# A change to a kernel

A Trainium2 kernel in raw Bass. Each change is traced through the code before it is run; then its result is given, and at the end why.

## The inputs

From the reference program:

~~~python
D_MODEL = 2048
BATCH = 1
SEQ = 512
DEPTH = 1
GLA_HEADS = 4
GLA_KEY_WIDTH = D_MODEL // 2
GLA_VAL_WIDTH = D_MODEL
GLA_DK = GLA_KEY_WIDTH // GLA_HEADS
GLA_DV = GLA_VAL_WIDTH // GLA_HEADS
GLA_GATE_RANK = 16
GLA_GATE_NORMALIZER = 16.0
GLA_CHUNK = 64
CONV_CHANNELS = D_MODEL
CONV_KERNEL = 31
PEER_HEADS = 8
PEER_N_KEYS = 128
PEER_N_EXPERTS = PEER_N_KEYS * PEER_N_KEYS
PEER_DKEY = 256
PEER_HALF = PEER_DKEY // 2
PEER_TOPK = 16
PEER_TOKEN_BLOCK = 128
EPS = 1e-6
IN_SIZES = (GLA_KEY_WIDTH, GLA_KEY_WIDTH, GLA_VAL_WIDTH, GLA_VAL_WIDTH,
            GLA_GATE_RANK, GLA_GATE_RANK, 2 * CONV_CHANNELS, D_MODEL, D_MODEL)
IN_WIDTH = 2 * GLA_KEY_WIDTH + 2 * GLA_VAL_WIDTH + 2 * GLA_GATE_RANK + 2 * CONV_CHANNELS + 2 * D_MODEL
kernel_name = "hybrid_gla_conformer_peer_encoder"
_drawn_inputs = setup_inputs
def setup_inputs(seed: int = 0) -> dict:
    key = jax.random.key(seed)
    ks = jax.random.split(key, 24)
    L, D = DEPTH, D_MODEL
    def nrm(k, shape, scale):
        return jax.random.normal(k, shape, jnp.float32) * scale
    return {
        "x": nrm(ks[0], (BATCH, SEQ, D), 1.0),
        "norm1_g": 1.0 + nrm(ks[1], (L, D), 0.02),
        "w_in": nrm(ks[2], (L, D, IN_WIDTH), D ** -0.5),
        "gla_gk_fwd_w": nrm(ks[3], (L, GLA_GATE_RANK, GLA_KEY_WIDTH), GLA_GATE_RANK ** -0.5),
        "gla_gk_fwd_b": nrm(ks[4], (L, GLA_KEY_WIDTH), 0.1),
        "gla_gk_bwd_w": nrm(ks[5], (L, GLA_GATE_RANK, GLA_KEY_WIDTH), GLA_GATE_RANK ** -0.5),
        "gla_gk_bwd_b": nrm(ks[6], (L, GLA_KEY_WIDTH), 0.1),
        "gla_onorm_g": 1.0 + nrm(ks[7], (L, GLA_HEADS, GLA_DV), 0.02),
        "gla_w_o": nrm(ks[8], (L, GLA_VAL_WIDTH, D), GLA_VAL_WIDTH ** -0.5),
        "conv_w": nrm(ks[9], (L, CONV_KERNEL, CONV_CHANNELS), CONV_KERNEL ** -0.5),
        "conv_b": nrm(ks[10], (L, CONV_CHANNELS), 0.01),
        "conv_ln_g": 1.0 + nrm(ks[11], (L, CONV_CHANNELS), 0.02),
        "conv_ln_b": nrm(ks[12], (L, CONV_CHANNELS), 0.01),
        "conv_w_pw2": nrm(ks[13], (L, CONV_CHANNELS, D), CONV_CHANNELS ** -0.5),
        "w_out": nrm(ks[14], (L, D, D), D ** -0.5),
        "norm2_g": 1.0 + nrm(ks[15], (L, D), 0.02),
        "peer_w_q": nrm(ks[16], (L, D, PEER_HEADS * PEER_DKEY), D ** -0.5),
        "peer_keys": nrm(ks[17], (L, PEER_HEADS, 2, PEER_N_KEYS, PEER_HALF), PEER_HALF ** -0.5),
        "peer_u": nrm(ks[18], (L, PEER_N_EXPERTS, D), D ** -0.5),
        "peer_v": nrm(ks[19], (L, PEER_N_EXPERTS, D), PEER_HEADS ** -0.5),
        "final_norm_g": 1.0 + nrm(ks[20], (D,), 0.02),
    }
def setup_inputs(seed=0):
    import zlib
    import numpy as np
    out = dict(_drawn_inputs(seed))
    spreads = {}
    factors = {'gla_gk_fwd_b': 3.084,
     'gla_gk_bwd_b': 3.06,
     'gla_onorm_g': 46.358,
     'conv_b': 4.042,
     'conv_ln_g': 40.974,
     'conv_ln_b': 80.518,
     'final_norm_g': 23.715,
     'norm2_g': 15.858}
    for name, (base, spread) in spreads.items():
        noise = np.random.default_rng([zlib.crc32(name.encode()), seed]).standard_normal(out[name].shape)
        drawn = base * np.exp(spread * noise) if base else spread * noise
        out[name] = __import__('jax').numpy.asarray(drawn.astype(out[name].dtype))
    for name, factor in factors.items():
        out[name] = (out[name] * factor).astype(out[name].dtype)
    return out
~~~

## The kernel

This version passes the check below. Parts that the changes do not touch are left out, as marked.

~~~python
import concourse.bass as bass
from concourse import mybir
from contextlib import ExitStack
import numpy as np
P = 128
F32 = mybir.dt.float32
U32 = mybir.dt.uint32
I32 = mybir.dt.int32
ALU = mybir.AluOpType
ACT = mybir.ActivationFunctionType
AX = mybir.AxisListType
D = 2048
T = 512
KT = D // P
# ... lines 15 to 23 left out
PH = 8
NK = 128
TOP = 16
# ... lines 27 to 34 left out
T1 = T - P
# ... lines 36 to 39 left out
TN = T1 - PAD
# ... lines 41 to 52 left out
SB_MA1 = SB_OG1 + 32
SB_MA1_LAST = SB_MA1 + 36
SB_GB1 = SB_MA1_LAST + 8
SB_PW1 = SB_GB1 + 16
SB_OUT1 = SB_PW1 + 16
SB_WQ1 = SB_OUT1 + 16
SB_MA2 = SB_WQ1 + 2 * PH
SB_MB2 = SB_MA2 + 32
SB_OUT2 = SB_MB2 + 32
SB_WQ2 = SB_OUT2 + 16
# ... lines 63 to 69 stand in the diff
IT_AT = (2, 5)
X1_AT = 80
GB_AT = 79
XC_AT, SQUARE_AT = 84, 85
RSTD_AT, ROOT_AT, RECIP_AT = 89, 89, 90
SCALE1_AT, SILU1_AT = 91, 91
PW_AT = 95
SCALE2_AT, SILU2_AT = 96, 97
RES1_AT = (103, 105, 107, 109)
# ... lines 79 to 91 stand in the diff
GATE_OUT_AT = 12
SCORES_AT = 13
SUMS_AT, ROOTS_AT, SCALE_AT = 9, 12, 14
QUERY_FROM, QUERY_STEP = 4, 4
class Chain:
    def __init__(self, eng, sem):
        self.eng, self.sem, self.n = eng, sem, 0
    def enter(self):
        self.start = self.n
    def leave(self):
        self.wait()
        self.eng.sem_inc(self.sem, self.start - self.n)
# ... lines 104 to 112 left out
def hold(eng, sem, value, passed):
    eng.wait_ge(sem, value)
    eng.sem_inc(passed, 1)
def hybrid_block(nc, x, x_t, col_rows, w_in, w_v, w_ga, w_gb, w_gk, gk_f_w, gk_b_w, onorm_g, w_o, w_oq, w_pw2, w_pwq, w_out, norm2_g, w_q,
# ... lines 117 to 120 left out
    with ctx:
        def sb(name, shape, dt=F32):
            return ctx.enter_context(nc.sbuf_tensor(name, shape, dt))
        def sem(name):
            return ctx.enter_context(nc.semaphore(name))
        def view(t, off, *shape):
            n = 1
            for s in shape:
                n *= s
            a = t[:, off:off + n]
            if len(shape) == 2:
                a = a.rearrange("p (a b) -> p a b", b=shape[1])
            elif len(shape) == 3:
                a = a.rearrange("p (a b c) -> p a b c", b=shape[1], c=shape[2])
            return a
        arena_h = sb("arena_h", [P, KT * T])
# ... lines 137 to 154 stand in the diff
        x2 = view(arena_o, 0, KT, T)
        cv = view(arena_c, 0, KT, T)
        h2 = view(arena_c, 0, KT, T)
        sq_x = view(arena_c, 0, KT, T)
        rstd_x = view(arena_c, SG, T)
        wgk = view(arena_c, SG + T, KT, 32 + RANK)
        o_ = [0]
        def take(*shape):
            n = 1
            for d in shape:
# ... lines 165 to 187 left out
        gbc_o = take(D)
        gkw = take(DK)
        glow = take(T)
        assert o_[0] <= SG, o_[0]
        sig0 = view(arena_c, RU, 2, 2, GL)
        upad0 = view(arena_c, RU + 600, 2, P + 2 * PAD)
        sigm0 = view(arena_c, RU + 1024, 2, 512)
        tmp0 = view(arena_c, RU + 4096, 512)
        mg0 = view(arena_c, RU + 6144, 4, 512)
        rstd0 = view(arena_c, RU + 1792, P)
        root0 = view(arena_c, RU + 1920, P)
        mgT0 = view(arena_c, RU + 2048, KT, P)
        sq0 = view(arena_c, RU + 4096, KT, P)
        junk0 = view(arena_c, RU + 6144, KT, P)
        s_0 = cv[:, :, P:2 * P].rearrange("p (c h) n -> p c h n", h=PH)
        u_keep = gate_all[:, 16:31, :].rearrange("p u k -> p (u k)").rearrange("p (t r) -> p t r", r=PAD)
        u_next = idx_all[:, 16:31, :].rearrange("p u k -> p (u k)").rearrange("p (t r) -> p t r", r=PAD).bitcast(F32)
        upad1 = view(arena_c, SG, 2, T1 + 2 * PAD)
        sig1 = view(arena_c, SG + 828, 2, T1)
        sigm1 = view(arena_c, SG + 1596, 2, P)
        sqr1 = view(arena_c, SG, 2, T1)
        rstd1 = view(arena_c, SG + 768, T1)
        tmp1 = view(arena_c, SG + 1200, 2, P)
        sgb1 = view(arena_c, MG, KT, P)
        mgT1 = hT[:, :, 0:P]
        qh1 = view(arena_c, SG + 1596, 2, P)
        s_1 = view(arena_c, MG, 2, PH, NK)
        sigm2 = view(arena_c, SG + 1200, 2, T2)
        mgT2 = hT[:, :, 0:T2]
        h2T2 = view(arena_h, 2 * D, KT, T2)
        gbc2_2 = view(arena_h, D, D)
        junk2 = view(arena_h, 0, KT, P)
# ... lines 220 to 230 stand in the diff
        def topk_work(at, n, **more):
            w, o = {}, at
            for name, shape, kind in (
                    ("vals", (2 * n, TOP), F32), ("s_rep0", (NK,), F32), ("s_rep1", (NK,), F32),
                    ("best", (n, TOP), F32),
                    ("pa", (n, TOP), F32), ("pb", (n, TOP), F32), ("ia", (n, TOP), F32), ("ib", (n, TOP), F32),
                    ("idxf", (2 * n, TOP), F32), ("ee", (n, TOP), F32), ("es", (n,), F32),
                    ("idx_u", (2 * n, TOP), U32), ("pos_u", (n, TOP), U32), ("pos_a", (n, TOP), U32),
                    ("pos_b", (n, TOP), U32)):
                w[name] = view(arena_c, o, *shape)
                if kind == U32:
                    w[name] = w[name].bitcast(U32)
# ... lines 243 to 246 left out
        work_00, end = topk_work(MG + 1280, 1, cand=view(arena_c, MG + 768, TOP * TOP),
                                 cand2=view(arena_c, MG + 1024, TOP * TOP),
                                 onehot=view(arena_c, MG + 1792, 1, TOP, TOP))
        assert end <= MG + 1792
        REST = PH - 1
        def spare(t, off, *shape):
            n = int(np.prod(shape))
            a = cv[:, 8 + t, 2 * P + off:2 * P + off + n]
            return a.rearrange("p (a b) -> p a b", b=shape[1]) if len(shape) == 2 else a
        half = REST * TOP
        work_0 = dict(vals=spare(0, 0, 2 * REST, TOP), s_rep=(spare(1, 0, NK), spare(1, NK, NK)),
# ... lines 258 to 260 left out
                      idx_u=spare(6, 0, 2 * REST, TOP).bitcast(U32), pos_u=spare(7, 0, REST, TOP).bitcast(U32),
                      pos_a=spare(7, half, REST, TOP).bitcast(U32),
                      pos_b=view(arena_c, MG + 256, REST, TOP).bitcast(U32),
                      cand=work_00["cand"], cand2=work_00["cand2"],
                      onehot=cv[:, 0:REST, 2 * P:4 * P].rearrange("p h (a b) -> p h a b", b=TOP))
        work_1, end = topk_work(SG, 1, cand=view(arena_c, SG + 600, TOP * TOP),
                                cand2=view(arena_c, SG + 856, TOP * TOP),
                                onehot=view(arena_c, SG + 856, 1, TOP, TOP))
        assert end <= SG + 600
        work_2, end = topk_work(SG, NB2, cand=view(arena_c, MG + 512, TOP * TOP),
                                cand2=view(arena_c, MG + 768, TOP * TOP),
# ... lines 272 to 285 stand in the diff
        act_g2 = view(arena_h, 2 * D + 544, 2, TOP)
        act_w2 = view(arena_h, 2 * D + 576, 2, TOP)
        gbc_f = view(arena_h, 3 * D, D)
        sq_f = view(arena_c, MG + 2048, KT, P)
        y_last = view(arena_h, 0, D)
        ps = [ctx.enter_context(nc.psum_tensor(f"bank{n}", [P, 512], F32)) for n in range(8)]
        const_step = sem("const_step")
        consts = sem("consts")
        x_in = [sem(f"x_in{b}") for b in range(NB)]
        cols_in = sem("cols_in")
# ... lines 296 to 347 left out
        ln0, ln1 = ({what: sem(f"ln{n}_{what}")
                     for what in ("sum", "xc", "sq", "ms", "root", "scaled", "act")}
                    for n in range(2))
        ln0["added"] = sem("ln0_added")
# ... lines 352 to 362 left out
        n2_h = sem("n2_h")
        n2_tr = sem("n2_tr")
        n2_ev = sem("n2_ev")
        keys_in = sem("keys_in")
        pq_mm = sem("pq_mm")
        pq_ev = sem("pq_ev")
        s_mm = sem("s_mm")
        s_ev = sem("s_ev")
        sm_in = sem("sm_in")
# ... lines 372 to 378 stand in the diff
        w_ready = sem("w_ready")
        diag1_ready = sem("diag1_ready")
        mix1_free = sem("mix1_free")
        idx2_ready = sem("idx2_ready")
        uv_ready = [sem(f"uv_ready{s}") for s in range(SLOTS)]
        dotted2 = sem("dotted2")
        uv_used = sem("uv_used")
        act2_done = sem("act2_done")
        diag_ready = sem("diag_ready")
# ... lines 388 to 407 left out
        def _(sp):
# ... lines 409 to 463 left out
            for half in range(2):
                part = slice(half * (D // 2), (half + 1) * (D // 2))
                sp.wait_ge(fin_y, NB + half)
                sp.dma_start(out_d[NB - 1][:, part], y_last[:, part]).then_inc(out_done, 16)
            sp.wait_ge(out_done, 16 * (NB + 1))
        @block.gpsimd
        def _(pool):
            G = nc.gpsimd
            G.memset(ident[:], 0.0).then_inc(const_step, 1)
# ... lines 473 to 479 stand in the diff
                            pattern=[[1, P]], channel_multiplier=-1).then_inc(consts, 1)
            G.memset(reset, 1.0).then_inc(const_step, 1)
            pool.wait_ge(const_step, 3)
            G.memset(reset.rearrange("p (c t) -> p c t", t=P)[:, :, 0:1], 0.0).then_inc(consts, 1)
            G.iota(iota_i[:], pattern=[[1, TOP]], base=0, channel_multiplier=0).then_inc(const_step, 1)
            pool.wait_ge(const_step, 4)
            G.tensor_copy(iota16[:], iota_i[:]).then_inc(consts, 1)
            for U in range(2 * PH):
                pool.wait_ge(idx_ready, U + 1)
# ... lines 489 to 500 stand in the diff
                with pool.Fori(0, PH // 2) as i:
                    for m in range(2):
                        hold(pool, idx_sem, i * 2 + (idx_first + m + 1), pool_passed)
                        for k in range(TOP):
                            n = m * TOP + k
                            at = bass.IndirectOffsetOnAxis(ap=idx[:, m, k:k + 1], axis=0)
                            hold(pool, uv_used, i * 2 * TOP + (first + n + 1), pool_passed)
                            s = n % SLOTS
                            pool.indirect_dma_start(out=uv_row[s], out_offset=None, in_=uv_tab, in_offset=at)\
                                .then_inc(uv_ready[s], 16)
            pair_gathers(idx_ready, idx_cur, 2 * PH, 0)
            pair_gathers(idx2_ready, idx_cur2, 0, PH * TOP)
        @block.scalar
        def _(act):
# ... lines 515 to 517 left out
            for c in range(4):
                act.wait_ge(x_in[c], 16)
                A(sq_x[:, 4 * c:4 * c + 2, :], hT[:, 4 * c:4 * c + 2, :], ACT.Square).then_inc(n1_sq, 1)
            act.wait_ge(n1_ms, 1)
            A(rstd_x, rstd_x, ACT.Sqrt).then_inc(n1_root, 1)
            act.dma_start(gbc_o, onorm_g.rearrange("a h e -> a (h e)").broadcast_to([P, D])).then_inc(gbc_in, 16)
# ... lines 524 to 580 left out
            act.dma_start(gbc2, norm2_g.broadcast_to([P, D])).then_inc(gbc_in, 16)
# ... lines 582 to 592 left out
            for g in range(4):
                act.wait_ge(ln0["xc"], g + 1)
                A(sq0[:, 4 * g:4 * g + 4, :], cv[:, 4 * g:4 * g + 4, 0:P], ACT.Square).then_inc(ln0["sq"], 1)
            group_gate0(0)
            act.wait_ge(ln0["ms"], 1)
            A(root0, rstd0, ACT.Sqrt).then_inc(ln0["root"], 1)
            def ln_out(ln, t, lo, hi):
                A(cv[:, t, lo:hi], cv[:, t, lo:hi], ACT.Silu, bias=cols[:, t, R_LB:R_LB + 1],
                  scale=cols[:, t, R_LG:R_LG + 1]).then_inc(ln["act"], 1)
            for t in range(KT):
                act.wait_ge(ln0["scaled"], t // 4 + 1)
                ln_out(ln0, t, 0, P)
# ... lines 605 to 641 left out
            def expert(U, k, dots=dotted, ahead=0):
                one = slice(k, k + 1)
                act.wait_ge(dots, U * TOP + (k + 1 + ahead))
                A(act_g[:, one], act_u[:, one], ACT.Gelu).then_inc(act_done, 1)
                act.wait_ge(act_done, U * TOP + (k + 1))
                A(act_w[:, one], act_g[:, one], ACT.Copy, scale=gate_all[:, bass.ds(U, 1), k]).then_inc(w_ready, 1)
            for h in range(PH):
# ... lines 649 to 652 left out
                for n, head in EARLY.items():
# ... lines 654 to 662 left out
            def first_taps(j):
                act.wait_ge(pair["glu1"]["use"], 2 * j + 4)
                for m in range(2):
                    t = 2 * j + m
                    A(cv[:, t, P:T], upad1[:, m, 0:T1], ACT.Identity, bias=cols[:, t, R_CB:R_CB + 1],
                      scale=cols[:, t, R_CW:R_CW + 1]).then_inc(tap1, 1)
            def og1_silu(j, s):
                for m in range(2):
                    act.wait_ge(og1["mm"], 4 * j + 2 * s + m + 1)
                    bank = ps[4 + 2 * s + m][:, 0:T1]
# ... lines 673 to 687 left out
            def beside(s):
                for j in range(8):
                    r = s - TURN_AT[j]
# ... lines 691 to 703 left out
                if 0 <= s - SQUARE_AT < 4:
                    for t in range(4 * (s - SQUARE_AT), 4 * (s - SQUARE_AT) + 4):
# ... lines 706 to 708 left out
                        A(sqr1[:, t % 2, :], cv[:, t, P:T], ACT.Square).then_inc(ln1["sq"], 1)
# ... lines 710 to 722 left out
                if s == PW_AT + 9:
                    act.wait_ge(pair["mb1"]["use"], 2 + 8)
                    act.dma_start(gbc2, norm2_g.broadcast_to([P, D])).then_inc(gbc_in, 16)
# ... lines 726 to 745 left out
                if s == NORM2_AT:
                    act.wait_ge(out2["free"], 4 + 8)
                    act.dma_start(gbc2_2, norm2_g.broadcast_to([P, D])).then_inc(gbc_in, 16)
                    norm2_sum(2, junk2)
                    act.wait_ge(n2_sum, 3)
                    norm2_sum(3, junk2)
                if s == NORM2_AT + 1:
                    norm2_root(2)
                    norm2_root(3)
                if NORM2_AT + 3 <= s < NORM2_AT + 5:
                    norm2_out(s - NORM2_AT - 1)
                if s == QUERY2_AT:
                    queries_out(2 * PH, 0, NB2, qh2)
                    scores_out(2 * PH, 0, NB2, lambda c: s_2[:, c])
                if s == STEPS - TOP + SCORES_AT:
# ... lines 761 to 773 stand in the diff
                for k in range(TOP):
                    expert(U, k, dotted2, -STEPS)
                    act.wait_ge(w_ready, U * TOP + (k + 1))
                    act.wait_ge(uv_used, U * TOP + (k + 1 - STEPS))
                    A(diag1[:, k % SLOTS, :], ident[:], ACT.Copy, scale=act_w[:, k:k + 1]).then_inc(diag1_ready, 1)
                    after(k)
            with act.Fori(2 * PH, 3 * PH - 2) as U:
                def head_beside(k):
                    if k == EXP_AT:
                        exponentials(U + 1, 1, work_2)
# ... lines 784 to 799 left out
            def two_units(i, after):
                for n in range(2 * TOP):
# ... lines 802 to 806 left out
                    A(act_w2[:, m, one], act_g2[:, m, one], ACT.Copy,
                      scale=gate_all[:, bass.ds(i * 2 + (SIDE + m), 1), k]).then_inc(act2_done, 1)
                    act.wait_ge(act2_done, i * 4 * TOP + (2 * n + 2))
                    act.wait_ge(uv_used, i * 2 * TOP + (PH * TOP + n + 1))
                    A(diag[:, n % SLOTS, :], ident[:], ACT.Copy, scale=act_w2[:, m, one]).then_inc(diag_ready, 1)
# ... lines 812 to 820 left out
            def gains_load():
                act.wait_ge(mix1_free, PH + 1)
                act.dma_start(gbc_f, final_g.rearrange("(a d) -> a d", a=1).broadcast_to([P, D])).then_inc(gbc_in, 16)
# ... lines 824 to 831 left out
        def _(dve):
            V = nc.vector
            chain = Chain(dve, dve_chain)
            def mean_square(dst, src, n):
                return V.tensor_scalar(small[:, dst:dst + 1], small[:, src:src + 1], 1.0 / n, EPS, ALU.mult, ALU.add)
            def inverse(dst, src):
                return V.reciprocal(small[:, dst:dst + 1], small[:, src:src + 1])
            for p in pair.values():
                dve.sem_inc(p["use"], 2)
            dve.sem_inc(og1["used"], 4)
# ... lines 842 to 848 stand in the diff
                dve.wait_ge(x_in[c], 16)
                chain.step(V.tensor_tensor(mine, hT[:, 4 * c + 2:4 * c + 4, :], hT[:, 4 * c + 2:4 * c + 4, :], ALU.mult))
                dve.wait_ge(n1_sq, c + 1)
                V.tensor_tensor(sq_x[:, 4 * c:4 * c + 2, :], sq_x[:, 4 * c:4 * c + 2, :], mine, ALU.add)\
                    .then_inc(n1_sum, 1)
            dve.wait_ge(n1_mm, 1)
            V.tensor_scalar(rstd_x, ps[0][:], EPS, None, ALU.add).then_inc(n1_ms, 1)
            dve.wait_ge(n1_root, 1)
            chain.step(V.reciprocal(rstd_x, rstd_x))
# ... lines 858 to 861 left out
            dve.wait_ge(consts, 5)
            dve.wait_ge(gbc_in, 16)
            with dve.Fori(0, HEADS) as h:
# ... lines 865 to 899 left out
                def merge_scores(c):
# ... lines 901 to 905 left out
                    V.copy_predicated(p_t[:, c % 2, :], causal.bitcast(U32), bank[:, 0:P]).then_inc(sc_done, 1)
# ... lines 907 to 934 left out
            with dve.Fori(0, KT // 4) as i:
                chain.enter()
                for m in range(2):
# ... lines 938 to 944 left out
                    for r in range(TAPS):
                        for t in range(2):
                            tile = i * 4 + (2 * m + t)
                            dst = cv[:, bass.ds(tile, 1), 0:P].rearrange("p a t -> p (a t)")
# ... lines 949 to 966 left out
            def add_tiles(first):
                chain.step(V.tensor_tensor(sq0[:, 0:8, :], first[:, 0:8], first[:, 8:16], ALU.add))
                chain.step(V.tensor_tensor(sq0[:, 0:4, :], sq0[:, 0:4, :], sq0[:, 4:8, :], ALU.add))
                chain.step(V.tensor_tensor(sq0[:, 0:2, :], sq0[:, 0:2, :], sq0[:, 2:4, :], ALU.add))
                V.tensor_tensor(sq0[:, 0, :], sq0[:, 0, :], sq0[:, 1, :], ALU.add).then_inc(ln0["added"], 1)
# ... lines 972 to 981 left out
            add_tiles(cv[:, :, 0:P])
            for n in range(8):
                og0_scale(n)
            dve.wait_ge(ln0["sum"], 1)
            for g in range(4):
                dst = cv[:, 4 * g:4 * g + 4, 0:P]
                V.tensor_tensor(dst, dst, ps[0][:, 0:P].unsqueeze(1).broadcast_to([P, 4, P]), ALU.subtract)\
                    .then_inc(ln0["xc"], 1)
            dve.wait_ge(ln0["sq"], 4)
            add_tiles(sq0)
            merge0(0)
            dve.wait_ge(ln0["sum"], 2)
            V.tensor_scalar(rstd0, ps[1][:, 0:P], EPS, None, ALU.add).then_inc(ln0["ms"], 1)
            dve.wait_ge(ln0["root"], 1)
            V.reciprocal(rstd0, root0).then_inc(ln0["ms"], 1)
            dve.wait_ge(ln0["ms"], 2)
            for g in range(4):
                dst = cv[:, 4 * g:4 * g + 4, 0:P]
                V.tensor_tensor(dst, dst, rstd0.unsqueeze(1).broadcast_to([P, 4, P]), ALU.mult)\
                    .then_inc(ln0["scaled"], 1)
# ... lines 1002 to 1009 left out
            def norm2_mean(b):
                dve.wait_ge(n2_sum, b + 1)
                mean_square(36 + b, 32 + b, D).then_inc(n2_ms, 1)
            def norm2(b, gain):
                dve.wait_ge(n2_root, b + 1)
                chain.step(inverse(44 + b, 40 + b))
                V.scalar_tensor_tensor(block_of(h2, b), block_of(x2, b), small[:, 44 + b:45 + b],
                                       gain, ALU.mult, ALU.mult).then_inc(n2_h, 1)
# ... lines 1018 to 1036 left out
            def topk_parts(first, count, nb, scores, w, place_in):
# ... lines 1038 to 1072 left out
                def softmax():
# ... lines 1074 to 1076 left out
                    chain.step(V.tensor_tensor(place_in(gate_all), ee,
# ... lines 1078 to 1098 left out
                    if k == GATE_OUT_AT:
                        softmax()
                return after
            def dot(n):
                there, value = landed(n)
                dve.wait_ge(there, value)
                row = by_tile(slot_of(n)[:, 0:D])
                V.scalar_tensor_tensor(row, row, 1.0, block_of(h2, n // P), ALU.mult, ALU.mult,
                                       accum_out=act_u[:, n % TOP:n % TOP + 1]).then_inc(dotted, 1)
# ... lines 1108 to 1114 stand in the diff
                p = pair["glu1"]
                if j:
                    dve.wait_ge(cv1_done, 2 * j)
                chain.mark(V.tensor_copy(upad1[:, :, 0:PAD], u_keep[:, 2 * j:2 * j + 2, :]))
                chain.step(V.tensor_copy(upad1[:, :, PAD:2 * PAD], u_next[:, 2 * j:2 * j + 2, :]))
                for m in range(2):
                    dve.wait_ge(p["val"], 2 * j + m + 1)
                    dve.wait_ge(p["sig"], 2 * j + m + 1)
                    V.tensor_tensor(upad1[:, m, 2 * PAD:PAD + T1], ps[2 + m][:, 0:TN], sig1[:, m, 0:TN], ALU.mult)\
                        .then_inc(p["use"], 1)
                dve.wait_ge(p["use"], 2 * j + 4)
            def conv1(j, first, end):
                for n in range(first, end):
                    r, m = n // 2, n % 2
                    dst = cv[:, 2 * j + m, P:T]
# ... lines 1130 to 1134 left out
                    ins = V.scalar_tensor_tensor(dst, upad1[:, m, r:r + T1], tap, dst, ALU.mult, ALU.add)
# ... lines 1136 to 1140 left out
            def og1_scale(j, s):
                for m in range(2):
                    t = 4 * j + 2 * s + m
                    dve.wait_ge(og1["sig"], t + 1)
                    V.tensor_tensor(oT[:, t, P:T], ps[4 + 2 * s + m][:, 0:T1], oT[:, t, P:T], ALU.mult)\
# ... lines 1146 to 1175 left out
            def beside(s):
                for j in range(8):
                    r, steps = s - TURN_AT[j], TURN_AT[j + 1] - TURN_AT[j]
# ... lines 1179 to 1184 left out
                if 0 <= s - XC_AT < 4:
                    dve.wait_ge(ln1["sum"], 1)
                    dve.wait_ge(cv1_done, KT)
                    mean = ps[0][:, 0:T1].unsqueeze(1).broadcast_to([P, 2, T1])
                    for g in range(2 * (s - XC_AT), 2 * (s - XC_AT) + 2):
                        dst = cv[:, 2 * g:2 * g + 2, P:T]
                        V.tensor_tensor(dst, dst, mean, ALU.subtract).then_inc(ln1["xc"], 1)
                if s == RSTD_AT:
                    dve.wait_ge(ln1["sq_used"], KT)
                    V.tensor_scalar(rstd1, ps[1][:, 0:T1], EPS, None, ALU.add).then_inc(ln1["ms"], 1)
# ... lines 1195 to 1197 left out
                if 0 <= s - SCALE1_AT < 2:
                    dve.wait_ge(ln1["ms"], 2)
                    for g in range(2 * (s - SCALE1_AT), 2 * (s - SCALE1_AT) + 2):
                        dst = cv[:, 4 * g:4 * g + 4, P:2 * P]
                        V.tensor_tensor(dst, dst, rstd1[:, 0:P].unsqueeze(1).broadcast_to([P, 4, P]), ALU.mult)\
                            .then_inc(ln1["scaled"], 1)
                if 0 <= s - SCALE2_AT < 4:
                    for g in range(2 * (s - SCALE2_AT), 2 * (s - SCALE2_AT) + 2):
                        dst = cv[:, 2 * g:2 * g + 2, 2 * P:T]
                        V.tensor_tensor(dst, dst, rstd1[:, P:T1].unsqueeze(1).broadcast_to([P, 2, T2]), ALU.mult)\
# ... lines 1208 to 1239 left out
            def indices(U):
                V.tensor_copy(idx_cur[:, U % 2, :], idx_all[:, U, :]).then_inc(idx_ready, 1)
# ... lines 1242 to 1246 left out
            for h in range(1, PH):
                find[2 * h - 2]()
                find[2 * h - 1]()
                for n, head in EARLY.items():
# ... lines 1251 to 1256 left out
            chain.step(V.memset(upad1[:, :, PAD + T1:], 0.0))
            for U in range(2 * PH):
# ... lines 1259 to 1262 left out
                for k in range(TOP):
                    s = U * TOP + k
                    if s in EARLY:
                        continue
                    dot(s)
                    takes = s in TURN_AT[:8]
                    if takes:
                        glu1_take(TURN_AT.index(s))
# ... lines 1271 to 1276 left out
                    if s < SUMS_FROM and not takes:
# ... lines 1278 to 1283 left out
            def close(U, b=2):
                dve.wait_ge(uv_used, U * TOP + (TOP + SLOTS - STEPS))
                add_sums(b, 4, mix1_free)
                dve.wait_ge(mix1_free, U + (2 - 2 * PH))
            def unit(U, b, after, closes=2):
                for k in range(TOP):
                    s = k % SLOTS
                    dve.wait_ge(uv_ready[s], (U - 2 * PH) * (16 * TOP // SLOTS) + (HAD + 16 * (k // SLOTS + 1)))
                    row = by_tile(uv_row[s][:, 0:D])
                    V.scalar_tensor_tensor(row, row, 1.0, block_of(h2, b), ALU.mult, ALU.mult,
                                           accum_out=act_u[:, k:k + 1]).then_inc(dotted2, 1)
# ... lines 1295 to 1297 left out
                    if k == COPY_AT:
                        nxt = U + 1
                        V.tensor_copy(idx_cur[:, bass.ds(nxt % 2, 1), :], idx_all[:, bass.ds(nxt, 1), :])\
# ... lines 1301 to 1310 left out
            def final_means(blocks):
                for b in blocks:
                    dve.wait_ge(fin_sum, b + 1)
                    mean_square(52 + b, 48 + b, D).then_inc(fin_ms, 1)
# ... lines 1315 to 1320 left out
            def two_units(b, lu, after, first=False):
                for n in range(2 * TOP):
                    m, k = n // TOP, n % TOP
                    s = n % SLOTS
                    dve.wait_ge(uv_ready[s], (lu + PH) * (16 * TOP // SLOTS) + (HAD + 16 * (n // SLOTS + 1)))
                    row = by_tile(uv_row[s][:, 0:D])
                    V.scalar_tensor_tensor(row, row, 1.0, block_of(h2, b), ALU.mult, ALU.mult,
                                           accum_out=act_u2[:, m, k:k + 1]).then_inc(dotted2, 1)
                    if k == TOP // 2:
                        dve.wait_ge(uv_used, lu * TOP + (PH * TOP + m * TOP + SLOTS))
                        V.tensor_copy(idx_cur2[:, 1 - m:2 - m, :], idx_all[:, bass.ds(lu + (SIDE + m + 1), 1), :])\
                            .then_inc(idx2_ready, 1)
                    if n == LAST_CLOSE_AT:
                        if first:
                            close(SIDE - 1)
                        else:
                            dve.wait_ge(uv_used, lu * TOP + (PH * TOP + SLOTS))
                            add_sums(b, 4, mix_free)
                            dve.wait_ge(mix_free, lu + 2)
                    if n == TOP + LAST_CLOSE_AT:
                        dve.wait_ge(uv_used, lu * TOP + (PH * TOP + TOP + SLOTS))
# ... lines 1342 to 1356 left out
            dve.wait_ge(uv_used, 2 * PH * TOP + SLOTS)
# ... lines 1358 to 1361 left out
            for half in range(2):
                part = slice(half * (D // 2), (half + 1) * (D // 2))
# ... lines 1364 to 1368 left out
        def _(pe):
            M = nc.tensor.matmul
# ... lines 1371 to 1375 left out
                                                   src(4 * g + q), ident[:])
                    last.then_inc(done, 1)
            def tile_ready(n, i=None, per=0):
                if i is None:
                    pe.wait_ge(w_in_slot[n % RING], 16 * (n // RING + 1))
                else:
                    pe.wait_ge(w_in_slot[n % RING], i * (16 // RING * per) + 16 * (n // RING + 1))
            pe.sem_inc(w_used, RING - 1)
            pe.wait_ge(consts, 2)
# ... lines 1385 to 1391 stand in the diff
                pe.wait_ge(n1_done, k + 1)
                last = M(ps[6][0:32 + RANK, :], wgk[:, k, :], hT[:, k, :], start=k == 0, stop=k == KT - 1)
            last.then_inc(glow_mm, 1)
            def project(slot, act_in, bank, lo=0, hi=T, at=0):
                for k in range(KT):
                    last = M(ps[bank][:, at:at + hi - lo], w_tile(slot)[:, k, :], act_in[:, k, lo:hi],
                             start=k == 0, stop=k == KT - 1)
                    if k == 0:
                        last.then_inc(w_used, 1)
                return last
            def scores(h, c):
                if c >= 2:
                    pe.wait_ge(sc_done, h * 4 + (c - 1))
                for d in range(2):
                    for m in range(MT):
                        last = M(ps[4 + c % 2][:, d * P:d * P + P], km[:, d, m, c * P:c * P + P],
# ... lines 1408 to 1417 left out
            for h in range(HEADS):
# ... lines 1419 to 1427 left out
                for u in range(4):
                    rank = slice(32 * (u // 2), 32 * (u // 2) + RANK)
                    M(ps[4 + u][:], gkw[rank, (u % 2) * P:(u % 2) * P + P], glow[rank, :],
                      start=True, stop=True).then_inc(z_mm, 1)
                pe.wait_ge(q_ev, h * 4 + 4)
                for s in range(4):
                    tile_ready(4 + s, h, HEAD_TILES)
                    for k in range(QUART):
                        kk = s * QUART + k
                        for b in range(NB):
                            last = M(ps[b][:], hT[:, kk, b * P:b * P + P], w_quart(s)[:, k, :],
# ... lines 1439 to 1453 left out
                for j, c in enumerate((3, 2, 1)):
                    if j == 2:
                        pe.wait_ge(ub_done, h * 6 + 2)
                    for m in range(MT):
                        M(ps[2 * (j % 2) + m][:], kmT[:, c, 1, m * P:m * P + P], v_tok[:, c, :],
                          start=True, stop=True).then_inc(ub_mm, 1)
                pe.wait_ge(ub_done, h * 6 + 6)
                for c in range(NB):
                    if c < NB - 1:
# ... lines 1463 to 1465 left out
                        for m in range(MT):
                            M(ps[m][:], kmT[:, c, 0, m * P:m * P + P], v_tok[:, c, :],
# ... lines 1468 to 1479 left out
                    for n, (lhs, rhs) in enumerate(terms):
                        last = M(ps[6 + c % 2][:], lhs, rhs, start=n == 0, stop=n == len(terms) - 1)
# ... lines 1482 to 1493 left out
                with pe.Fori(0, KT // 4) as i:
                    for m in range(2):
                        pe.wait_ge(p["use"], i * 2 + (base + m + 1))
                        two_tiles(first + 4 * m, i, 8, hT, 4 + 2 * m, lo, hi).then_inc(p["gate"], 1)
                        two_tiles(first + 4 * m + 2, i, 8, val_in, 5 + 2 * m, lo, hi).then_inc(p["val"], 1)
            pairs("glu0", SB_GLU0, hT, 0, GL)
            for n in range(8):
                if n == 4:
                    pe.wait_ge(pair["glu0"]["use"], 2 + 8)
# ... lines 1503 to 1509 stand in the diff
                    for k in range(QUART):
                        kk = s * QUART + k
                        last = M(ps[bank][:], tokens[:, kk, 0:P], w_quart(s)[:, k, :],
                                 start=kk == 0, stop=kk == KT - 1)
                        if k == 0:
                            last.then_inc(w_used, 1)
                return last
            def groups0(first, val_in, base):
                p = pair["m0"]
                for n in range(4):
                    m = n % 2
                    pe.wait_ge(p["use"], base + n + 1)
                    columns(first + 8 * n, None, 0, hT, 4 + 2 * m).then_inc(p["gate"], 1)
# ... lines 1523 to 1529 stand in the diff
            groups0(SB_MB0, cv, 4)
            def merged_turn(g):
                pe.wait_ge(mg0_done, g + 1)
                for q in range(4):
                    last = nc.tensor.transpose(ps[2 + g][:, q * P:q * P + P], mg0[:, g, q * P:q * P + P], ident[:])
                last.then_inc(mg0_tr, 1)
            for g in range(4):
                merged_turn(g)
            def project_out(i, first, lhs, nb, bank0, out, ready=None):
                for g in range(2):
                    for s in range(4):
# ... lines 1541 to 1543 left out
                        for k in range(QUART):
                            kk = s * QUART + k
                            for b in range(nb):
                                if kk == 0:
                                    pe.wait_ge(out["free"], i * (2 * nb) + (g * nb + b + 1))
                                last = M(ps[bank0 + g * nb + b][:], lhs(kk, b), w_quart(s)[:, k, :],
# ... lines 1550 to 1556 left out
            def norm2_turn(b):
                pe.wait_ge(n2_h, b + 1)
# ... lines 1559 to 1562 left out
            def head_scores(hg, m, nb, qh):
                for c in range(2):
                    pe.wait_ge(pq_ev, hg * 2 + (c + 1))
                    key = keysT[:, bass.ds((hg % PH) * 2 + c, 1), :].rearrange("p a n -> p (a n)")
                    for b in range(nb):
                        last = M(ps[4 * m + 2 + c][:, b * NK:b * NK + NK], qh[:, c, b * P:b * P + P], key,
# ... lines 1569 to 1608 left out
            for a in range(2):
                ma1(SB_MA1_LAST + 4 * a, 0, 8, a, 6 + a + 1)
            def mb1_gate(n):
                if n >= 4:
                    pe.wait_ge(pair["mb1"]["sig"], n - 3)
                two_tiles(SB_GB1 + 2 * n, None, 0, hT, 4 + n % 4, P, 2 * P).then_inc(pair["mb1"]["gate"], 1)
            pe.wait_ge(pair["ma1"]["use"], 2 + 8)
            for n in range(4):
                mb1_gate(n)
# ... lines 1618 to 1629 stand in the diff
            with pe.Fori(0, KT // 4) as i:
                for m in range(2):
                    pe.wait_ge(pair["mb1"]["use"], i * 2 + (m + 1))
                    two_tiles(SB_PW1 + 2 * m, i, 4, cv, 2 + m, P, 2 * P).then_inc(pair["mb1"]["val"], 1)
            pe.wait_ge(mg1_done, 8)
            pe.wait_ge(pair["mb1"]["sig"], 8)
            with pe.Fori(0, 2) as i:
                project_out(i, SB_OUT1, lambda kk, b: mgT1[:, kk, :], 1, 4, out1)
            norm2_turn(1)
            pe.wait_ge(n2_ev, 8)
# ... lines 1640 to 1643 left out
            pairs("m2", SB_MA2, oT, 2 * P, T)
            pe.wait_ge(pair["m2"]["use"], 2 + 8)
            pe.wait_ge(ln1["act"], 2 * KT)
            pairs("m2", SB_MB2, cv, 2 * P, T, 8)
            pe.wait_ge(pair["m2"]["use"], 2 + 16)
            with pe.Fori(0, 2) as i:
                project_out(i, SB_OUT2, lambda kk, b: mgT2[:, kk, b * P:b * P + P], NB2, 0, out2)
            for b in range(2, NB):
                norm2_turn(b)
            pe.wait_ge(n2_ev, 16)
# ... lines 1654 to 1660 stand in the diff
                    last = M(ps[4 + q][:], diag1[:, s % SLOTS, :], slot_of(s)[:, D + q * 512:D + q * 512 + 512],
                             start=s == SUMS_FROM, stop=s == STEPS - 1)
                last.then_inc(uv_used if s >= STEPS - SLOTS else row_used, 1)
                if s == QUERY2_AT:
                    head_scores(2 * PH, 0, NB2, qh2)
                first = (s - QUERY2_AT - 1) * QUERY_STEP
                if 0 <= first < 2 * KT:
                    for step in range(first, first + QUERY_STEP):
                        c, kk = step // KT, step % KT
                        if kk == 0:
                            tile_ready(SB_WQ2 + 2 + c, 0, 4)
                        last = M(ps[c][:, 0:T2], w_tile(2 + c)[:, kk, :], h2T2[:, kk, :],
# ... lines 1673 to 1677 left out
                if s == STEPS - TOP + SCORES_AT:
                    head_scores(2 * PH + 1, 0, NB2, qh2)
            def products(i, heads):
                for m in range(2):
                    for k in range(TOP):
# ... lines 1683 to 1685 left out
                        pe.wait_ge(diag1_ready, i * 2 * TOP + (STEPS - SUMS_FROM + n + 1))
                        for q in range(4):
                            last = M(ps[4 + q][:], diag1[:, k % SLOTS, :], uv_row[k % SLOTS][:, D + q * 512:D + q * 512 + 512],
# ... lines 1689 to 1693 left out
                        if 0 <= first < 2 * KT:
                            for step in range(first, first + QUERY_STEP):
# ... lines 1696 to 1698 left out
                                last = M(ps[c][:, 0:T2], w_tile(2 * m + c)[:, kk, :], h2T2[:, kk, :],
# ... lines 1700 to 1709 left out
            with pe.Fori(0, (UNITS - SIDE) // 2) as i:
                for n in range(2 * TOP):
                    m, k = n // TOP, n % TOP
                    s = n % SLOTS
# ... lines 1714 to 1718 left out
                    for q in range(4):
                        last = M(ps[4 * m + q][:], diag[:, s, :], uv_row[s][:, D + q * 512:D + q * 512 + 512],
# ... lines 1721 to 1730 left out
def laid_out(inputs):
# ... lines 1732 to 1735 left out
    ga = OGK + 2 * RANK + 2 * D
    out["w_ga"] = in_quarters(w_in[:, ga:ga + D])
    out["w_gb"] = in_quarters(w_in[:, ga + D:])
# ... lines 1739 to 1745 left out
    rows = np.concatenate([inputs["norm1_g"], inputs["conv_b"], inputs["conv_ln_g"], inputs["conv_ln_b"],
                           inputs["conv_w"][0], decay_b], axis=0)
    out["col_rows"] = rows.reshape(ROWS, KT, P).transpose(2, 1, 0)
    for name in ("gla_w_o", "conv_w_pw2", "peer_w_q"):
        out[name] = in_tiles(inputs[name][0])
    out["w_out"] = in_quarters(inputs["w_out"][0])
    out["peer_uv"] = np.concatenate([inputs["peer_u"][0], inputs["peer_v"][0]], axis=1)
    return out
def kernel(**inputs):
    import numpy as np
# ... lines 1756 to 1762 stand in the diff
        a = np.ascontiguousarray(inputs[name])
        arrays["in_" + name] = a
        args.append(nc.dram_tensor("in_" + name, a.shape, mb.dt.from_np(a.dtype), kind="ExternalInput").ap())
    out = nc.dram_tensor("out_0", (1, T, D), mb.dt.float32, kind="ExternalOutput").ap()
    hybrid_block(nc, *args, out)
    r = run_bass_kernel_spmd(nc, [arrays], core_ids=[0])
    return r.results[0]["out_0"]
~~~

## The check

Each version is built for the chip and then run in the instruction-level simulator with its race detector on. The run must end, and the outputs must be finite and agree with the reference within bounds. A version can fail by a data race, a semaphore race, a deadlock, NaN or inf, wrong values, a read of memory that it has not written, or a refusal by the build. The simulator fills memory that was never written with NaN and refuses most reads of bytes that still belong to an earlier tile.

## Change 1, to the kernel above

~~~diff
--- before.py
+++ after.py
@@ -63,7 +63,6 @@
 UNITS = NB * PH
 SIDE = 3 * PH
 STEPS = 2 * PH * TOP
-FIRST_SLOTS = 3
 SLOTS = 4
 TURN_AT = (3, 14, 25, 36, 46, 55, 64, 73, 81)
 OG_AT = (4, 7)
@@ -79,13 +78,13 @@
 NORM1_AT = 110
 QUERY1_AT = 115
 FIND_AT = 5
-EARLY = {0: 3, 1: 4, 2: 5}
+EARLY = {0: 3, 1: 4, 2: 5, 3: 6}
 M2_AT, M2_EVERY = P + 4, 5
 X2_AT = P + 46
 RES2_AT = (P + 85, P + 89, P + 93, P + 97)
 NORM2_AT = P + 98
 QUERY2_AT = P + 109
-FOUR_FROM, SUMS_FROM = P + 104, P + 106
+SUMS_FROM = P + 106
 COPY_AT = 11
 CLOSE_AT, LAST_CLOSE_AT = 0, 1
 EXP_AT = 11
@@ -137,18 +136,18 @@
         arena_o = sb("arena_o", [P, KT * T])
         YB = KT * T
         YB = KT * T
-        RU, MG = YB, YB + 2 * FIRST_SLOTS * D
+        RU, MG = YB, YB + 2 * SLOTS * D
         SG = MG + 4096
-        arena_c = sb("arena_c", [P, SG + 2080])
+        arena_c = sb("arena_c", [P, SG + 1932])
         wring = sb("wring", [P, RING * TILE])
         ident = sb("ident", [P, P])
-        ones_d = sb("ones_d", [P, P])
         iota_i = sb("iota_i", [P, TOP], I32)
         iota16 = sb("iota16", [P, TOP])
         cols = sb("cols", [P, KT, ROWS])
         small = sb("small", [P, 64])
         idx_all = sb("idx_all", [P, UNITS + 1, TOP], U32)
         gate_all = sb("gate_all", [P, UNITS, TOP])
+        ones_d = gate_all[:, PH:2 * PH, :].rearrange("p u k -> p (u k)")
         hT = view(arena_h, 0, KT, T)
         h2T = view(arena_h, 0, KT, T)
         oT = view(arena_o, 0, KT, T)
@@ -220,11 +219,11 @@
         qh2 = view(arena_c, SG + 1200, 2, T2)
         junk_h = hT[:, :, 0:P]
         s_2 = view(arena_c, MG, 2, NB2, NK)
-        first_row = [view(arena_c, RU + s * 2 * D, 2 * D) for s in range(FIRST_SLOTS)]
-        act_u = view(arena_c, SG + 2000, TOP)
-        act_g = view(arena_c, SG + 2016, TOP)
-        act_w = view(arena_c, SG + 2032, TOP)
-        idx_cur = view(arena_c, SG + 2048, 2, TOP).bitcast(U32)
+        uv_row = [view(arena_c, RU + s * 2 * D, 2 * D) for s in range(SLOTS)]
+        act_u = view(arena_c, SG + 1852, TOP)
+        act_g = view(arena_c, SG + 1868, TOP)
+        act_w = view(arena_c, SG + 1884, TOP)
+        idx_cur = view(arena_c, SG + 1900, 2, TOP).bitcast(U32)
         gbc2 = view(arena_c, MG, D)
         keysT = view(arena_c, MG + 2048, 2 * PH, NK)
         qh0 = view(arena_c, MG, 2, P)
@@ -272,14 +271,11 @@
                                 onehot=view(arena_c, MG + 1024, NB2, TOP, TOP))
         assert end <= SG + 1200
         diag1 = cols[:].rearrange("p k r -> p (k r)")[:, 0:SLOTS * P].rearrange("p (s f) -> p s f", f=P)
-        uv_row = [view(arena_h, 0, 2 * D)] + [first_row[s % FIRST_SLOTS] for s in range(FOUR_FROM - 3, FOUR_FROM)]
-        HAD = 16 * (STEPS - FOUR_FROM) // SLOTS
+        HAD = 16 * STEPS // SLOTS
         def slot_of(n):
-            return first_row[n % FIRST_SLOTS] if n < FOUR_FROM else uv_row[(n - FOUR_FROM) % SLOTS]
+            return uv_row[n % SLOTS]
         def landed(n):
-            if n < FOUR_FROM:
-                return row_ready[n % FIRST_SLOTS], 16 * (n // FIRST_SLOTS + 1)
-            return uv_ready[(n - FOUR_FROM) % SLOTS], 16 * ((n - FOUR_FROM) // SLOTS + 1)
+            return uv_ready[n % SLOTS], 16 * (n // SLOTS + 1)
         idx_cur2 = view(arena_c, SG + 1760, 2, TOP).bitcast(U32)
         diag = view(arena_h, 2 * D, SLOTS, P)
         act_u2 = view(arena_h, 2 * D + 512, 2, TOP)
@@ -372,7 +368,6 @@
         sm_exp = sem("sm_exp")
         s_free = sem("s_free")
         idx_ready = sem("idx_ready")
-        row_ready = [sem(f"row_ready{s}") for s in range(FIRST_SLOTS)]
         dotted = sem("dotted")
         row_used = sem("row_used")
         act_done = sem("act_done")
@@ -473,7 +468,7 @@
             pool.wait_ge(const_step, 1)
             G.affine_select(out=ident[:], in_=ident[:], compare_op=ALU.not_equal, fill=1.0, base=0,
                             pattern=[[-1, P]], channel_multiplier=1).then_inc(consts, 1)
-            G.memset(ones_d[:], 1.0 / D).then_inc(consts, 1)
+            G.memset(ones_d, 1.0 / D).then_inc(consts, 1)
             G.memset(causal, 1.0).then_inc(const_step, 1)
             pool.wait_ge(const_step, 2)
             G.affine_select(out=causal, in_=causal, compare_op=ALU.is_ge, fill=0.0, base=0,
@@ -489,12 +484,7 @@
                 for k in range(TOP):
                     n = U * TOP + k
                     at = bass.IndirectOffsetOnAxis(ap=idx_cur[:, U % 2, k:k + 1], axis=0)
-                    if n < FOUR_FROM:
-                        pool.wait_ge(row_used, n + 1)
-                    else:
-                        pool.wait_ge(row_used, n)
-                        if n == FOUR_FROM:
-                            pool.wait_ge(n2_h, 4)
+                    pool.wait_ge(row_used, n + 1)
                     pool.indirect_dma_start(out=slot_of(n), out_offset=None, in_=uv_tab, in_offset=at)\
                         .then_inc(landed(n)[0], 16)
             def pair_gathers(idx_sem, idx, idx_first, first):
@@ -761,13 +751,13 @@
                     queries_out(2 * PH + 1, 0, NB2, qh2)
                     act.wait_ge(s_free, 2 * PH + 1)
                     scores_out(2 * PH + 1, 0, NB2, lambda c: s_2[:, c])
-            for s in range(len(EARLY) - 1, STEPS):
+            for s in range(2, STEPS):
                 if s >= len(EARLY):
                     expert(s // TOP, s % TOP)
                 if s >= SUMS_FROM:
                     k = s % TOP
                     act.wait_ge(w_ready, s + 1)
-                    act.wait_ge(row_used, s)
+                    act.wait_ge(row_used, s + 1)
                     A(diag1[:, s % SLOTS, :], ident[:], ACT.Copy, scale=act_w[:, k:k + 1]).then_inc(diag1_ready, 1)
                 beside(s)
             def unit_on_diag(U, after):
@@ -842,7 +832,7 @@
             for o in (out0, out1):
                 dve.sem_inc(o["free"], 2)
             dve.sem_inc(out2["free"], 4)
-            dve.sem_inc(row_used, FIRST_SLOTS)
+            dve.sem_inc(row_used, SLOTS)
             dve.sem_inc(mix_free, 2)
             for c in range(4):
                 mine = sq_x[:, 4 * c + 2:4 * c + 4, :]
@@ -1108,7 +1098,7 @@
             def add_row(n):
                 b, k = n // P, n % TOP
                 dve.wait_ge(w_ready, n + 1)
-                dve.wait_ge(row_used, n + FIRST_SLOTS)
+                dve.wait_ge(row_used, n + SLOTS)
                 V.scalar_tensor_tensor(block_of(x2, b), by_tile(slot_of(n)[:, D:2 * D]),
                                        act_w[:, k:k + 1], block_of(x2, b), ALU.mult, ALU.add).then_inc(row_used, 1)
             def glu1_take(j):
@@ -1385,7 +1375,7 @@
             for c in range(4):
                 pe.wait_ge(n1_sum, c + 1)
                 for m in range(2):
-                    last = M(ps[0][:], ones_d[:], sq_x[:, 4 * c + m, :], start=c + m == 0, stop=c == 3 and m == 1)
+                    last = M(ps[0][:], ones_d, sq_x[:, 4 * c + m, :], start=c + m == 0, stop=c == 3 and m == 1)
             last.then_inc(n1_mm, 1)
             pe.wait_ge(wgk_in, 16)
             for k in range(KT):
@@ -1503,7 +1493,7 @@
                 two_tiles(SB_OG0 + 2 * n, None, 0, hT, n, 0, P).then_inc(og0["mm"], 1)
             pe.wait_ge(og0["used"], 1)
             pe.wait_ge(ln0["added"], 1)
-            M(ps[0][:, 0:P], ones_d[:], sq0[:, 0, :], start=True, stop=True).then_inc(ln0["sum"], 1)
+            M(ps[0][:, 0:P], ones_d, sq0[:, 0, :], start=True, stop=True).then_inc(ln0["sum"], 1)
             def columns(first, i, per, tokens, bank):
                 for s in range(4):
                     tile_ready(first + s, i, per)
@@ -1523,7 +1513,7 @@
                     columns(first + 8 * n + 4, None, 0, val_in, 5 + 2 * m).then_inc(p["val"], 1)
                     if base + n == 0:
                         pe.wait_ge(ln0["added"], 2)
-                        M(ps[1][:, 0:P], ones_d[:], sq0[:, 0, :], start=True, stop=True).then_inc(ln0["sum"], 1)
+                        M(ps[1][:, 0:P], ones_d, sq0[:, 0, :], start=True, stop=True).then_inc(ln0["sum"], 1)
             pe.wait_ge(og0["used"], 8)
             groups0(SB_MA0, oT, 0)
             pe.wait_ge(ln0["act"], KT)
@@ -1618,12 +1608,12 @@
             pe.wait_ge(pair["glu1"]["use"], 2 + KT)
             pe.wait_ge(cv1_done, KT)
             for t in range(KT):
-                last = M(ps[0][:, 0:T1], ones_d[:], cv[:, t, P:T], start=t == 0, stop=t == KT - 1)
+                last = M(ps[0][:, 0:T1], ones_d, cv[:, t, P:T], start=t == 0, stop=t == KT - 1)
             last.then_inc(ln1["sum"], 1)
             for n in range(4):
                 for t in range(4 * n, 4 * n + 4):
                     pe.wait_ge(ln1["sq"], t + 1)
-                    M(ps[1][:, 0:T1], ones_d[:], sqr1[:, t % 2, :], start=t == 0, stop=t == KT - 1)\
+                    M(ps[1][:, 0:T1], ones_d, sqr1[:, t % 2, :], start=t == 0, stop=t == KT - 1)\
                         .then_inc(ln1["sq_used"], 1)
                 mb1_gate(4 + n)
             pe.wait_ge(ln1["act"], KT)
@@ -1654,7 +1644,7 @@
             for c in range(2):
                 tile_ready(SB_WQ2 + c, 0, 4)
                 project(SB_WQ2 + c, h2T2, c, 0, T2).then_inc(pq_mm, 1)
-            pe.wait_ge(row_used, SUMS_FROM + FIRST_SLOTS)
+            pe.wait_ge(row_used, SUMS_FROM + SLOTS)
             for s in range(SUMS_FROM, STEPS):
                 pe.wait_ge(diag1_ready, s - SUMS_FROM + 1)
                 for q in range(4):
@@ -1756,7 +1746,7 @@
     import concourse.bacc as bacc
     from concourse import mybir as mb
     from concourse.bass_utils import run_bass_kernel_spmd
-    nc = bacc.Bacc("TRN2", target_bir_lowering=False, num_devices=1)
+    nc = bacc.Bacc("TRN2", target_bir_lowering=False, num_devices=1, dynamic_dma_scratch_size=1024)
     arrays, args = {}, []
     inputs = laid_out({name: np.asarray(a) for name, a in inputs.items()})
     for name in _INS:
~~~

### Trace

1. The hunks, in order.
- Constants: `FIRST_SLOTS` (3) and `FOUR_FROM` go; `SLOTS = 4` serves every step; `EARLY` gains `3: 6`; `TURN_AT` stays.
- Layout: `MG` and `SG` move up; `arena_c` ends at `SG + 1932`; `ones_d` becomes columns of `gate_all`, units 8 to 15.
- Views: `uv_row` is four slots from `RU`; `act_u`, `act_g`, `act_w`, `idx_cur` move to `SG+1852..1932`.
- `HAD`, `slot_of`, `landed`: modulo 4, semaphores `uv_ready`; `row_ready` goes.
- Pool: `G.memset(ones_d, ...)`; one wait `row_used >= n + 1`; the wait on `n2_h` goes.
- Scalar: loop from literal 2; diag wait `s + 1`.
- Vector: initial `row_used` 4; `add_row` waits `n + SLOTS`.
- PE: `ones_d` without `[:]`; wait `SUMS_FROM + SLOTS`.
- Builder: `dynamic_dma_scratch_size=1024`.

2. Space. `YB = 8192`, `RU = 8192`, `MG = 8192 + 16384 = 24576`, `SG = 28672`, `arena_c` 30604 words. Before: 20480, 24576, 26656. Growth is 3948 words, 15792 bytes; dropping `ones_d` returns 512, a net of 15280. The Trainium skill's SBUF page gives 224 KiB less a 16 KiB descriptor scratch. If the argument sets that scratch to 1024 bytes, 15360 bytes come back, 80 more than the growth. `RING`, `TILE` and `ROWS` are in omitted lines, so the absolute total is not formed, but the net is a decrease. Whether 1024 bytes suffice for the rings depends on unseen builder behaviour; it remains a small risk.

3. Do the moved SG views collide? `upad1` is 2 × (384 + 30) = 828 words; `sig1` is 828..1596; `sigm1` and `qh1` are 1596..1852. `act_u` starts at 1852, `act_g` at 1868, `act_w` at 1884, `idx_cur` at 1900..1932. `qh2` ends at 1712 and `idx_cur2` at 1792. No printed view crosses 1852, so this closes.

4. `ones_d` in `gate_all`. Units 8 to 15 by 16 columns are 128 contiguous words, a legal stationary operand in SBUF, written by Pool under that name before the `consts` count. `u_keep` uses units 16 to 30, so it is disjoint. When do gates of block 1 overwrite it? Heads of block 0 fill units 0 to 7; block 1 is normalised only from `NORM1_AT = 110`. The last read of `ones_d` is the `ln1["sq"]` matmul, and vector waits `ln1["sq_used"], KT` at `RSTD_AT = 89`. The overwrite is therefore ordered after the reads. `causal` and `reset` are defined in omitted lines, so their placement cannot be checked.

5. Slot counts. Vector starts `row_used` at 4. Pool's waits for n=0..3 are 1..4, satisfied at once; n=4 needs 5, the release of row 0, which held slot 0. `add_row(n)` waits `n + 4`, exactly 4 plus the n earlier adds. At s=234 the PE waits 238 = 4 + 234. The diag at s=238 reuses slot 238 % 4 and waits 239 = 4 + 235, the release through s=234. The last row, n=255, needs 256 = 4 + 252, and s=252..255 go to `uv_used` by `s >= STEPS - SLOTS`. These counts close.

6. Later phases. `HAD = 16 * 256 / 4 = 1024`: each `uv_ready` has 64 gathers behind it when unit 16 begins, and its k=0 wait is 1024 + 16. Pool's first hold needs `uv_used` 1, given by s=252 in the same slot. The dropped `n2_h` wait guarded slot 0 in `arena_h`; that slot is now at `RU`, so nothing there needs it.

7. `EARLY` with row 3. Scalar now begins its loop at 2 and skips `expert` for s=2 and 3 while still calling `beside(2)` and `beside(3)`. What does vector do at s=3? The printed consecutive lines are `if s in EARLY:` / `continue` / `dot(s)` / `takes = s in TURN_AT[:8]` / `if takes:` / `glu1_take(TURN_AT.index(s))`. `TURN_AT` begins with 3. Before, s=0,1,2 were skipped, and s=3 ran `glu1_take(0)`. Now s=3 is in `EARLY`, so `continue` leaves before `takes` is computed. The next member of `TURN_AT` is 14, which calls `glu1_take(1)`. `glu1_take(0)` is lost, as is whatever else the body does at s=3.

8. Can an omitted line make that call instead? Lines 1251 to 1256 and 1259 to 1262 are left out and unchanged. In the earlier version the printed call ran for j=0. An unconditional second call would add two extra `p["use"]` increments. The count has no such surplus: vector gives 2 at the start, each take gives 2, and PE waits `pair["glu1"]["use"], 2 + KT` = 18 = 2 + 8 × 2. Only a hidden branch tied to `EARLY` holding a turn step could repair it, and no printed line shows one.

9. Consequence. After the initial increment `pair["glu1"]["use"]` is 2. Scalar's `first_taps(0)` waits `2 * j + 4` = 4 before writing `cv[:, t, P:T]` and incrementing `tap1`. Only `glu1_take` is printed raising that count towards 4. At s=14 `glu1_take(1)` would first wait `cv1_done, 2`, which needs the convolution of turn 0. That convolution accumulates in place on the tiles which `first_taps(0)` initialises; the `tap1` wait inside `conv1` is in omitted lines. If vector stops there or at `cv1_done`, it never reaches the second take. Scalar is stopped in `first_taps(0)` in any case, and so issues no later `expert`; vector's `add_row` then stops on `w_ready`.

10. Could an unordered access be met before this? The early dots of rows 0 to 3 use separate slots, each with its own `uv_ready` wait of 16. `dotted` still rises in order 0, 1, 2, 3, 4. Should `conv1` lack a `tap1` wait, stale `cv` would be touched. No earlier fault appears.

11. Weighing. Slot arithmetic, the move of `ones_d` and the space change hold on the printed lines, with the descriptor scratch a minor doubt. The skipped turn at s=3 is certain on every schedule: scalar waits for `use` 4 while it stays at 2, and vector and PE then wait on scalar. The forecast is a deadlock; the remaining chance lies in an omitted line that takes turn 0 for an early step.

Verdict before the run: it deadlocks (chance of passing: 9 in 100).

### Result

The version deadlocked.

~~~text
DeadlockException: Deadlock detected!
simulate(): machine quiescent with 17 timeline(s) still parked — deadlock:
  core 0 I-1266: parked on SemWait { wait: SyncWait { sync_type: semaphore, id: 228, ant_name: Some("row_used"), wait_mode: sem_ge_imm, wait_value: Some(9), wait_reg: None }, receive_overhead_ns: 8 }
  core 0 I-14134: parked on SemWait { wait: SyncWait { sync_type: semaphore, id: 164, ant_name: Some("glu1_use"), wait_mode: sem_ge_reg, wait_value: None, wait_reg: Some("PE_tmp_14130") }, receive_overhead_ns: 12 }
  core 0 I-3206: parked on SemWait { wait: SyncWait { sync_type: semaphore, id: 164, ant_name: Some("glu1_use"), wait_mode: sem_ge_imm, wait_value: Some(4), wait_reg: None }, receive_overhead_ns: 8 }
[cut]
~~~

## Trying a fix

Step 7 found it: `continue` at s=3 skips `glu1_take(0)`. The message shows `glu1_use` parked at 4 and `row_used` at 9, so row 4 was never added. Row 3 must run in the loop again: dropping `3: 6` also restores anything hidden there.

~~~diff
--- before.py
+++ after.py
@@ -79,5 +79,5 @@
 QUERY1_AT = 115
 FIND_AT = 5
-EARLY = {0: 3, 1: 4, 2: 5, 3: 6}
+EARLY = {0: 3, 1: 4, 2: 5}
 M2_AT, M2_EVERY = P + 4, 5
 X2_AT = P + 46
~~~

Vector reaches `glu1_take(0)` at s=3, and the literal 2 in the scalar loop equals the former `len(EARLY) - 1`. The four slots, their counts and the moved `ones_d` stay. The steps after the stall, where PE and the pair gathers take over the slots, have not run yet; their printed counts close. An overlap with a left-out view is the main remaining risk, and it weighs little. Chance of passing: 85 in 100.

The patched version passed the check.

The run confirms that the lost first turn was the fault, and it reached the later steps that the forecast named as not yet run. The patch cures it but gives up the fourth early row, so row 3 is dotted in the loop again. "Row 3 must run in the loop again" is too strong: the take together with vector's `beside(3)` could also stand ahead of `continue`, untested. What is "hidden there" was a guess. Not run on a chip.

## Why change 1 failed

The deciding rule comes from the code: a `wait_ge` whose increments are never issued cannot be met on any schedule. Before the change, the keys 0, 1, 2 of `EARLY` all lay below the first entry of `TURN_AT`, and that alone protected the call. On a chip the same program would hang, since the Trainium skill's hang page names unsatisfiable semaphore waits as a cause; not run.

The trace in hindsight. Step 7 decided it, and step 9 named the exact wait and value in advance. Step 11 is loose where it has PE waiting on scalar: the message parks PE on `glu1_use` itself, whose increments the printed code takes from vector.

Steps 8 and 9 rested on left-out lines: whether lines near `EARLY` take turn 0, and which `tap1` wait `conv1` has. The message settles the first: no line took it. Step 2's scratch doubt and step 4's `ones_d` overlay stand in the patched version too, so they pass the simulator; whether 1024 bytes of scratch suffice on a chip is not settled.

To carry over. When a set of steps that a loop skips grows, check every other schedule table keyed by the same step for an entry that the `continue` now jumps over, and find who waits on that entry's increments.
